# A change to a kernel

A Trainium2 kernel in Tile for eight cores. Each change is traced through the code before it is run; then its result is given, and at the end why.

## The inputs

From the reference program:

~~~python
D_MODEL = 1024
BATCH = 1
SEQ = 1024
DEPTH = 1
D_MIX = D_MODEL
ATT_HEADS = 8
ATT_HEAD_DIM = 64
ATT_WIDTH = ATT_HEADS * ATT_HEAD_DIM
DILATED_GROUPS = ((128, 1), (512, 4), (2048, 16))
ATT_BLOCK = 128
MLSTM_HEADS = 4
MLSTM_HEAD_DIM = 128
MLSTM_WIDTH = MLSTM_HEADS * MLSTM_HEAD_DIM
MLSTM_CHUNK = 64
MLSTM_CONV = 4
D_FF = 2816
FFN_CONV = 3
EPS = 1e-6
PROJ_WIDTH = 3 * ATT_WIDTH + 4 * MLSTM_WIDTH + 2 * MLSTM_HEADS
SPLITS = (ATT_WIDTH, 2 * ATT_WIDTH, 3 * ATT_WIDTH,
          3 * ATT_WIDTH + MLSTM_WIDTH, 3 * ATT_WIDTH + 2 * MLSTM_WIDTH,
          3 * ATT_WIDTH + 3 * MLSTM_WIDTH, 3 * ATT_WIDTH + 4 * MLSTM_WIDTH,
          3 * ATT_WIDTH + 4 * MLSTM_WIDTH + MLSTM_HEADS)
kernel_name = "hymba_dilated_mlstm_convffn"
_first_inputs = setup_float32
_narrow_inputs = setup_float32
~~~

The reference program's inputs, by name, type and shape, before any split over the cores:

~~~text
x: bfloat16 [1, 1024, 1024]
w_in: bfloat16 [1, 1024, 3592]
mlstm_conv_w: bfloat16 [1, 4, 1024]
mlstm_conv_b: bfloat16 [1, 1024]
mlstm_i_bias: bfloat16 [1, 4]
mlstm_f_bias: bfloat16 [1, 4]
att_out_norm_w: bfloat16 [1, 512]
mlstm_out_norm_w: bfloat16 [1, 512]
w_out: bfloat16 [1, 1024, 1024]
mixer_norm_w: bfloat16 [1, 1024]
ffn_norm_w: bfloat16 [1, 1024]
w_ffn_up: bfloat16 [1, 1024, 5632]
ffn_conv_w: bfloat16 [1, 3, 5632]
ffn_conv_b: bfloat16 [1, 5632]
w_ffn_down: bfloat16 [1, 2816, 1024]
final_norm_w: bfloat16 [1024]
~~~

## The kernel

This version passes the check below. Lines that stand in the diff are not repeated here, as marked.

~~~python
import math
from contextlib import ExitStack
import ml_dtypes
import numpy as np
import concourse.bass as bass
from concourse import mybir
ACTF = mybir.ActivationFunctionType
ALU = mybir.AluOpType
AX = mybir.AxisListType
BF = mybir.dt.bfloat16
F32 = mybir.dt.float32
GROUPS = [list(range(8))]
EPS = 1e-6
NEG = -1e30
def input_shard_spec():
    return {
        "mlstm_i_bias": (None, ("core_a", "core_b")),
        "mlstm_f_bias": (None, ("core_a", "core_b")),
    }
def _bf16_round(v):
    u = np.asarray(v, np.float32).view(np.uint32)
    r = ((u + 0x7FFF + ((u >> 16) & 1)) & 0xFFFF0000).astype(np.uint32)
    return r.view(np.float32)
def _bias_table():
    best = None
    for k in range(-400, 400):
        t = float(_bf16_round(np.float32(k / 256.0)))
        e = 0.0
        for m in (2.0, 3.0):
            e = max(e, abs(float(_bf16_round(np.float32(t + math.log(m)))) - (t + math.log(m))))
        if best is None or e < best[0]:
            best = (e, t)
    t = best[1]
    return [NEG, t, t + math.log(2.0), t + math.log(3.0)]
def _consts():
    tab = np.array(_bias_table(), np.float32)
    a = np.arange(128)
    q = np.zeros((128, 1024), np.float32)
    qt = np.zeros((128, 1024), np.float32)
    for c in range(8):
        d = (7 - c) * 128 + a[:, None] - a[None, :]
        cnt = ((d >= 0) & (d <= 128)).astype(int) + ((d >= 0) & (d <= 512) & (d % 4 == 0)) + ((d >= 0) & (d % 16 == 0))
        m = tab[cnt]
        q[:, c * 128:(c + 1) * 128] = m
        qt[:, c * 128:(c + 1) * 128] = m.T
    ident = np.eye(128, dtype=np.float32)
    sel = np.zeros((8, 8, 128), np.float32)
    for i in range(8):
        sel[i, i, :] = 1.0
    tri = np.triu(np.ones((8, 8), np.float32), 1)
    b = ml_dtypes.bfloat16
    cb = np.concatenate([ident, -ident, q, qt], axis=1).astype(b)
    return cb, ident, sel.reshape(8, 1024), tri
def kernel(tc, ins, outs):
    nc = tc.nc
    out = outs[0][0]
    x = ins["x"][0]
    w_in = ins["w_in"][0]
    w_out = ins["w_out"][0]
    w_up = ins["w_ffn_up"][0]
    w_dn = ins["w_ffn_down"][0]
    V_, S_, T_, G_ = nc.vector, nc.scalar, nc.tensor, nc.gpsimd
    ccb, cid, csel, ctri = _consts()
    cb_d = nc.inline_tensor(ccb, name="c_cb")
    id_d = nc.inline_tensor(cid, name="c_id")
    sel_d = nc.inline_tensor(csel, name="c_sel")
    tri_d = nc.inline_tensor(ctri, name="c_tri")
    pid = nc.partition_id()
    hid = pid // 2
    with ExitStack() as es:
        cp = es.enter_context(tc.sbuf_pool(name="cp", bufs=1))
        wk = es.enter_context(tc.sbuf_pool(name="wk", bufs=3))
        pp = es.enter_context(tc.psum_pool(name="pp", bufs=2))
        def bank(name):
            return pp.tile([128, 512], F32, name=name, tag="a", bufs=5)
        def small(shape, dt, name):
# ... lines 77 to 82 stand in the diff
        idb, nidb, bq, bqt = cbt[:, 0:128], cbt[:, 128:256], cbt[:, 256:1280], cbt[:, 1280:2304]
        vec = ct([64, 128], BF, "vec")
        vec2 = ct([8, 352], BF, "vec2")
        V_.memset(vec[:], 0.0)
        sy, ac = nc.sync, nc.scalar
        def load_x(i):
            sy.dma_start(X[:, i, :], x[i * 128:(i + 1) * 128, :])
        def load_w(eng, o, n, s):
            eng.dma_start(W[:, :, o:o + n], w_in[:, bass.ds(s, n)].rearrange("(k p) c -> p k c", p=128))
        load_x(0)
        ac.dma_start(vec[0:8, :], ins["mixer_norm_w"][0].rearrange("(k p) -> k p", p=128))
        sy.dma_start(cbt[:, 0:256], cb_d[:, 0:256])
# ... lines 95 to 109 stand in the diff
        tri = ct([8, 8], F32, "tri")
        sy.dma_start(tri[:], tri_d[:])
        cw = ins["mlstm_conv_w"][0].rearrange("j (e c) -> e j c", e=2)
# ... lines 113 to 129 stand in the diff
            sy.dma_start(vec2[4 * gv:4 * gv + 3, :], fw[:, bass.ds(gv * 2816 + pid * 352, 352)])
            sy.dma_start(vec2[4 * gv + 3:4 * gv + 4, :], fb[:, bass.ds(gv * 2816 + pid * 352, 352)])
        xown = ct([128, 1024], BF, "xown")
        for g in range(8):
            sy.dma_start(xown[g * 16:(g + 1) * 16, :], x[bass.ds(g * 128 + pid * 16, 16), :])
        WO = ct([128, 8, 1024], BF, "WO")
        sy.dma_start(WO[0:64], w_out[0:512, :].rearrange("(r p) c -> p r c", p=64))
        sy.dma_start(WO[64:128], w_out[512:1024, :].rearrange("(r p) c -> p r c", p=64))
        WU = ct([128, 8, 704], BF, "WU")
        sy.dma_start(WU[:, :, 0:352], w_up[:, bass.ds(pid * 352, 352)].rearrange("(k p) c -> p k c", p=128))
# ... lines 140 to 153 stand in the diff
        thO = ct([128, 8, 64], F32, "thO")
        Z = ct([128, 2, 8], F32, "Z")
# ... lines 156 to 215 stand in the diff
            gz = wk.tile([128, 2, 8], F32, name="gz", bufs=1)
            for u in range(2):
                V_.tensor_scalar(gz[:, u, :], Z[:, u, :], ibias[:, u:u + 1], None, op0=ALU.add)
            zf = gz[:, 1, :]
# ... lines 220 to 229 stand in the diff
            gr = wk.tile([8, 2, 128], F32, name="gr", bufs=1)
# ... lines 231 to 237 stand in the diff
            A = wk.tile([8, 128], F32, name="A", bufs=1)
# ... lines 239 to 255 stand in the diff
            Ac = wk.tile([128, 8], F32, name="Ac", bufs=1)
            V_.tensor_scalar(Ac[:], g5[:, 0, :], math.log(0.25 * 128 ** -0.5), None, op0=ALU.add)
            S_.activation(em[:, e * 4:e * 4 + 4], g5[:, 1, e * 4:e * 4 + 4], ACTF.Exp, scale=-1.0)
            Mb = bank("Mb")
            for l in range(4):
                i = e * 4 + l
                T_.matmul(Mb[:, l * 128:(l + 1) * 128], sel[:, i * 128:(i + 1) * 128], M[:], start=True, stop=True)
            for j in range(e * 4 + 4):
                lo = max(j * 128, e * 512)
                S_.activation(DT[:, j, lo:(e + 1) * 512], Mb[:, lo - e * 512:], ACTF.Exp, bias=Ac[:, j:j + 1], scale=-1.0)
# ... lines 266 to 274 stand in the diff
            T_.transpose(vp[:], vec[:], idb[0:64, 0:64])
# ... lines 276 to 300 stand in the diff
            n = (i + 1) * 128
            return [(c, min(c + 512, n)) for c in range(0, n, 512)]
        def att_tile(i):
            e, l = i // 4, i % 4
            n = (i + 1) * 128
            qs = slice(i * 128, (i + 1) * 128)
            prev = -3.0e38
            for (c, d) in chunks(i):
                Sb = bank("S")
                T_.matmul(Sb[:, 0:d - c], qT[:, qs], kT[:, c:d], start=True, stop=True)
                jk = wk.tile([128, 512], BF, name="jk", bufs=1)
                if d == n:
                    acc = m65[:, i, 64:65]
                else:
                    m1 = wk.tile([128, 1], F32, name="m1")
                    acc = m1[:]
                V_.tensor_tensor_reduce(out=jk[:, 0:d - c], in0=Sb[:, 0:d - c], in1=bq[:, 1024 - n + c:1024 - n + d],
                                        scale=1.0, scalar=prev, op0=ALU.add, op1=ALU.max, accum_out=acc)
                prev = acc
            yield
            mp = small([65, 128], F32, "mp")
            T_.matmul(mp[:], m65[:, i, :], nidb, start=True, stop=True)
            S_.copy(qT[64:65, qs], mp[64:65, :])
            yield
            PT = wk.tile([128, 8, 128], BF, name="PT", bufs=3)
            for (c, d) in chunks(i):
                ST = bank("ST")
                T_.matmul(ST[:, 0:d - c], idb, bqt[:, 1024 - n + c:1024 - n + d], start=True, stop=False)
                for j in range(c // 128, d // 128):
                    T_.matmul(ST[:, j * 128 - c:(j + 1) * 128 - c], kT[:, j * 128:(j + 1) * 128], qT[:, qs], start=False, stop=(j == d // 128 - 1))
                S_.activation(PT[:, c // 128:d // 128, :], ST[:, 0:d - c].rearrange("p (j t) -> p j t", t=128), ACTF.Exp)
            yield
            PM = wk.tile([128, 8, 128], BF, name="PM", bufs=2)
            for (c, d) in chunks(i):
                SM = bank("SM")
                for j in range(c // 128, d // 128):
                    T_.matmul(SM[:, j * 128 - c:(j + 1) * 128 - c], mqk[1][:, j * 128:(j + 1) * 128], mqk[0][:, qs], start=True, stop=True)
                V_.tensor_tensor(PM[:, c // 128:d // 128, :], SM[:, 0:d - c].rearrange("p (j t) -> p j t", t=128), DT[:, c // 128:d // 128, qs], ALU.mult)
            yield
            oa = small([128, 2, 65], F32, "oa")
            for j in range(i + 1):
                T_.matmul(oa[:, 0, :], PT[:, j, :], VV[:, j, 0, :], start=(j == 0), stop=(j == i))
            for j in range(i + 1):
                T_.matmul(oa[:, 1, :], PM[:, j, :], VV[:, j, 1, :], start=(j == 0), stop=(j == i))
            V_.tensor_copy(O4[e][:, l], oa[:])
# ... lines 346 to 352 stand in the diff
            d2 = wk.tile([128, 4, 2], F32, name="d2", bufs=1)
            V_.scalar_tensor_tensor(d2[:, :, 1], o[:, :, 1, 64], -1.0, em[:, e * 4:e * 4 + 4], op0=ALU.mult, op1=ALU.max)
            V_.tensor_tensor(d2[:, :, 1], o[:, :, 1, 64], d2[:, :, 1], ALU.max)
            V_.tensor_copy(d2[:, :, 0], o[:, :, 0, 64])
            V_.tensor_tensor(d2[:], d2[:], d2[:], ALU.mult)
# ... lines 358 to 368 stand in the diff
                (rv,) = cc.sems
                inc = cc.remote_dma_broadcast_einops(R1[e][:].bitcast(I32), Y[e][:].bitcast(I32), remote_sem=rv,
# ... lines 371 to 406 stand in the diff
                T_.matmul(po[:, dt * 64:(dt + 1) * 64], xown[:, ds_], idb[:, e * 64:(e + 1) * 64], start=(dt == 0), stop=False)
                for r in range(8):
                    T_.matmul(po[:, dt * 64:(dt + 1) * 64], WO[:, r, ds_], yT[:, r, :], start=False, stop=(r == 7 and dt == 7))
# ... lines 410 to 432 stand in the diff
                inc = cc.remote_dma_broadcast_einops(HT[e][:].rearrange("p r k t -> p r (k t)"), hT[e][:].rearrange("p k t -> p (k t)"),
                                                     remote_sem=rv, repeat="R p f -> S p R f")
                cc.wait_inc(rv, inc, acquire=[HT[e][:]])
        AR = ct([128, 9, 8, 64], BF, "AR", tag="W")
        RB = ct([128, 3, 8, 64], BF, "RB")
        AT = [[AR[:, 3 * e + c] for c in range(3)] for e in range(2)]
        RT = [[AR[:, 6 + c] for c in range(3)], [RB[:, c] for c in range(3)]]
        uc = ct([128, 6, 2], F32, "uc")
        def up(e, c):
            n = CN[c]
            ys = []
            for gv in range(2):
                pu = bank("pu")
                o = gv * 352 + c * 128
# ... lines 447 to 480 stand in the diff
            for c in range(3):
                n = CN[c]
                nc.sync.dma_start(WD[c][0:n], wdr[:, c * 128:c * 128 + n, :].rearrange("r p c -> p r c"))
        def down(e):
            pd = bank("pd")
            for c in range(3):
                n = CN[c]
                for r in range(8):
# ... lines 489 to 560 stand in the diff
~~~

## The check

Each version is built for the chip and then run in the instruction-level simulator with its race detector on. The run must end, and the outputs must be finite and agree with the reference within bounds. A version can fail by a data race, a semaphore race, a deadlock, NaN or inf, wrong values, a read of memory that it has not written, or a refusal by the build. The simulator fills memory that was never written with NaN and refuses most reads of bytes that still belong to an earlier tile. Tile gives a tile its slot at its first write; tiles of one tag take their slots in the order in which the code first writes them, while other ready work may be reordered; a deadlock over slots is found when the kernel is built.

## Change 1, to the kernel above

~~~diff
--- before.py
+++ after.py
@@ -77,6 +77,10 @@
             return pp.tile(shape, dt, name=name, tag="s", bufs=3)
         def ct(shape, dt, name, tag=None):
             return cp.tile(shape, dt, name=name, tag=tag or name)
+        mhalf = ct([128, 8], F32, "mhalf")
+        V_.memset(mhalf[:], -0.5)
+        warm = ct([128, 1], F32, "warm")
+        S_.activation(warm[:], mhalf[:, 0:1], ACTF.Exp)
         X = ct([128, 8, 1024], BF, "X")
         W = ct([128, 8, 578], BF, "W")
         cbt = ct([128, 2304], BF, "cbt")
@@ -95,15 +99,17 @@
         load_x(1)
         load_w(ac, 384, 64, 1024 + pid * 64)
         load_w(ac, 448, 64, 2560 + pid * 64)
+        load_x(2)
         load_w(ac, 512, 64, 3072 + pid * 64)
+        load_x(3)
         load_w(sy, 576, 1, 3584 + hid)
         load_w(sy, 577, 1, 3588 + hid)
-        load_x(2)
-        load_x(3)
+        idf = ct([128, 128], F32, "idf")
+        sy.dma_start(idf[:], id_d[:])
         load_w(sy, 0, 64, pid * 64)
         load_w(sy, 64, 64, 512 + pid * 64)
-        idf = ct([128, 128], F32, "idf")
-        sy.dma_start(idf[:], id_d[:])
+        load_w(sy, 128, 128, 1536 + hid * 128)
+        load_w(sy, 256, 128, 2048 + hid * 128)
         ibias = ct([128, 2], BF, "ibias")
         sy.dma_start(ibias[:, 0:1], ins["mlstm_i_bias"][0:1, 0:1].to_broadcast([128, 1]))
         sy.dma_start(ibias[:, 1:2], ins["mlstm_f_bias"][0:1, 0:1].to_broadcast([128, 1]))
@@ -113,17 +119,18 @@
         sy.dma_start(vec[24:28, :], cw[0, :, bass.ds(hid * 128, 128)])
         sy.dma_start(vec[28:32, :], cw[1, :, bass.ds(hid * 128, 128)])
         sy.dma_start(vec[32:34, :], ins["mlstm_conv_b"][0].rearrange("(e c) -> e c", e=2)[:, bass.ds(hid * 128, 128)])
-        load_w(sy, 128, 128, 1536 + hid * 128)
-        load_w(sy, 256, 128, 2048 + hid * 128)
-        sy.dma_start(cbt[:, 256:1280], cb_d[:, 256:1280])
         sel = ct([8, 1024], F32, "sel")
         sy.dma_start(sel[:], sel_d[:])
+        load_x(4)
+        load_x(5)
+        sy.dma_start(cbt[:, 256:1280], cb_d[:, 256:1280])
+        load_x(6)
+        load_x(7)
         sy.dma_start(cbt[:, 1280:], cb_d[:, 1280:])
-        for i in range(4, 8):
-            load_x(i)
         sy.dma_start(vec[8:16, :], ins["ffn_norm_w"][0].rearrange("(k p) -> k p", p=128))
         sy.dma_start(vec[16:24, 0:64], ins["att_out_norm_w"][0].rearrange("(k p) -> k p", p=64))
         sy.dma_start(vec[16:24, 64:128], ins["mlstm_out_norm_w"][0].rearrange("(k p) -> k p", p=64))
+        sy.dma_start(vec[40:48, :], ins["final_norm_w"][:].rearrange("(k p) -> k p", p=128))
         fw = ins["ffn_conv_w"][0]
         fb = ins["ffn_conv_b"]
         for gv in range(2):
@@ -140,14 +147,10 @@
         sy.dma_start(WU[:, :, 352:704], w_up[:, bass.ds(2816 + pid * 352, 352)].rearrange("(k p) c -> p k c", p=128))
         wdr = w_dn.rearrange("(r q) c -> r q c", q=352)
         CN = (128, 128, 96)
-        FN = ct([64, 1024], BF, "FN")
-        sy.dma_start(FN[:], ins["final_norm_w"][:].unsqueeze(0).to_broadcast([64, 1024]))
-        mhalf = ct([128, 8], F32, "mhalf")
-        V_.memset(mhalf[:], -0.5)
-        onesf = ct([64, 128], F32, "onesf")
+        onesf = ct([128, 128], F32, "onesf")
         V_.memset(onesf[:], 1.0)
-        ones1 = ct([128, 1], BF, "ones1")
-        V_.memset(ones1[:], 1.0)
+        onesb = ct([128, 128], BF, "onesb")
+        V_.memset(onesb[:], 1.0)
         xT = [ct([128, 8, 512], BF, f"xT{e}") for e in range(2)]
         VV = ct([128, 8, 2, 65], BF, "VV")
         V_.memset(VV[:, :, :, 64:65], 1.0)
@@ -156,60 +159,82 @@
         V_.memset(Z[:], 0.0)
         qT = ct([65, 1024], BF, "qT")
         kT = ct([65, 1024], BF, "kT")
-        V_.memset(kT[64:65, :], 1.0)
-        V_.memset(qT[64:65, :], 0.0)
+        G_.memset(kT[64:65, :], 1.0)
+        G_.memset(qT[64:65, :], 0.0)
         m65 = ct([128, 8, 65], BF, "m65")
-        V_.memset(m65[:], 0.0)
+        G_.memset(m65[:], 0.0)
         zero8 = ct([8, 128], F32, "zero8")
         V_.memset(zero8[:], 0.0)
         pm = ct([1, 9], F32, "pm")
         V_.memset(pm[:], 0.0)
+        I32 = mybir.dt.int32
+        def rsqrt(dst, v, shape, iters=3, twice=None):
+            p, n = shape
+            b = wk.tile([128, n], F32, name=f"nb{n}", bufs=1)
+            y = wk.tile([128, n], F32, name=f"ny{n}", bufs=1)
+            t = wk.tile([128, n], F32, name=f"nt{n}", bufs=1)
+            bi, yy, tt = b[0:p].bitcast(I32), y[0:p], t[0:p]
+            V_.tensor_scalar(bi, v.bitcast(I32), 1, None, op0=ALU.logical_shift_right)
+            V_.tensor_scalar(yy.bitcast(I32), bi, -1.0, float(0x5F3759DF), op0=ALU.mult, op1=ALU.add)
+            for it in range(iters):
+                V_.tensor_tensor(tt, yy, yy, ALU.mult)
+                V_.scalar_tensor_tensor(tt, tt, -0.5, v, op0=ALU.mult, op1=ALU.mult)
+                last = it == iters - 1
+                V_.scalar_tensor_tensor(dst if last else yy, tt, 1.5, yy, op0=ALU.add, op1=ALU.mult)
+                if last and twice is not None:
+                    V_.scalar_tensor_tensor(twice, tt, 1.5, yy, op0=ALU.add, op1=ALU.mult)
         V0 = ct([128, 8], F32, "V0")
         vp = small([128, 8], BF, "vp0")
         T_.transpose(vp[:], vec[0:8, :], idb[0:8, 0:8])
         V_.tensor_copy(V0[:], vp[:])
-        def fold(lo, hi):
+        def fold(eng, lo, hi):
             for k in range(8):
-                V_.tensor_scalar(W[:, k, lo:hi], W[:, k, lo:hi], V0[:, k:k + 1], None, op0=ALU.mult)
+                eng.tensor_scalar(W[:, k, lo:hi], W[:, k, lo:hi], V0[:, k:k + 1], None, op0=ALU.mult)
+        ssx = ct([128, 8], F32, "ssx")
+        rsx = ct([128, 8], F32, "rsx")
+        rsh = ct([128, 8], F32, "rsh")
+        rsB = [ct([128, 512], F32, f"rsB{e}", tag="rsB") for e in range(2)]
         def x_tile(i):
             e, l = i // 4, i % 4
-            sq = wk.tile([128, 1024], BF, name="sq", bufs=1)
-            ss = wk.tile([128, 1], F32, name="ss", bufs=8)
-            S_.activation(sq[:], X[:, i, :], ACTF.Square, accum_out=ss[:])
-            rs = wk.tile([128, 1], F32, name="rs", bufs=8)
-            V_.tensor_scalar(rs[:], ss[:], 1.0 / 1024, EPS, op0=ALU.mult, op1=ALU.add)
-            G_.tensor_tensor(rs[:], rs[:], mhalf[:, 0:1], ALU.pow)
-            xn = wk.tile([128, 1024], BF, name="xn", bufs=2)
-            V_.tensor_scalar(xn[:], X[:, i, :], rs[:], None, op0=ALU.mult)
             tp = small([128, 8, 128], BF, "tp")
             for k in range(8):
-                T_.transpose(tp[:, k, :], xn[:, k * 128:(k + 1) * 128], idb)
+                T_.transpose(tp[:, k, :], X[:, i, k * 128:(k + 1) * 128], idb)
             if e == 0:
                 V_.tensor_copy(xT[e][:, :, l * 128:(l + 1) * 128], tp[:])
             else:
                 S_.copy(xT[e][:, :, l * 128:(l + 1) * 128], tp[:])
-            yield
+            sq = wk.tile([128, 1024], BF, name="sq", bufs=1)
+            S_.activation(sq[:], X[:, i, :], ACTF.Square, accum_out=ssx[:, i:i + 1])
+            if i % 2 == 1:
+                c = slice(i - 1, i + 1)
+                V_.tensor_scalar(ssx[:, c], ssx[:, c], 1.0 / 1024, EPS, op0=ALU.mult, op1=ALU.add)
+                rsqrt(rsx[:, c], ssx[:, c], (128, 2))
+                V_.tensor_scalar(rsh[:, c], rsx[:, c], 0.5, None, op0=ALU.mult)
+        def tok_scale(e):
+            p = bank("rp")
+            for l in range(4):
+                dg = wk.tile([128, 128], F32, name="dg", bufs=2)
+                V_.tensor_scalar(dg[:], idf[:], rsx[:, e * 4 + l:e * 4 + l + 1], None, op0=ALU.mult)
+                T_.matmul(p[:, l * 128:(l + 1) * 128], onesf[:], dg[:], start=True, stop=True)
+            S_.copy(rsB[e][:], p[:])
         def tm_tile(i):
             e, l = i // 4, i % 4
             tm = small([128, 194], F32, "tm")
             for k in range(8):
                 T_.matmul(tm[:], xT[e][:, k, l * 128:(l + 1) * 128], W[:, k, 384:578], start=(k == 0), stop=(k == 7))
-            V_.tensor_copy(VV[:, i, :, 0:64], tm[:, 0:128].rearrange("p (u c) -> p u c", u=2))
-            S_.activation(thO[:, i, :], tm[:, 128:192], ACTF.Tanh, scale=0.5)
-            V_.tensor_copy(Z[:, :, i:i + 1], tm[:, 192:194].unsqueeze(2))
-            yield
+            r = rsx[:, i:i + 1]
+            V_.tensor_scalar(Z[:, :, i:i + 1], tm[:, 192:194].unsqueeze(2), r, None, op0=ALU.mult)
+            V_.tensor_scalar(VV[:, i, :, 0:64], tm[:, 0:128].rearrange("p (u c) -> p u c", u=2), r, None, op0=ALU.mult)
+            S_.activation(thO[:, i, :], tm[:, 128:192], ACTF.Tanh, scale=rsh[:, i:i + 1])
         def proj(p, e, lo, hi):
             for k in range(8):
                 T_.matmul(p[:], W[:, k, lo:hi], xT[e][:, k, :], start=(k == 0), stop=(k == 7))
-                if k == 3:
-                    yield
         def qk(e):
             p = bank("pq")
-            yield from proj(p, e, 0, 128)
+            proj(p, e, 0, 128)
             sl = slice(e * 512, (e + 1) * 512)
-            S_.activation(qT[0:64, sl], p[0:64, :], ACTF.Identity, scale=0.125)
-            V_.tensor_copy(kT[0:64, sl], p[64:128, :])
-            yield
+            V_.scalar_tensor_tensor(qT[0:64, sl], p[0:64, :], 0.125, rsB[e][0:64, :], op0=ALU.mult, op1=ALU.mult)
+            V_.tensor_tensor(kT[0:64, sl], p[64:128, :], rsB[e][64:128, :], ALU.mult)
         DT = ct([128, 8, 1024], BF, "DT")
         em = ct([128, 8], F32, "em")
         def gates(e):
@@ -220,10 +245,19 @@
             ga = wk.tile([128, 8], F32, name="ga", bufs=1)
             V_.scalar_tensor_tensor(ga[:], zf, -1.0, zf, op0=ALU.mult, op1=ALU.min)
             S_.activation(ga[:], ga[:], ACTF.Exp)
-            S_.activation(ga[:], ga[:], ACTF.Ln, bias=1.0)
+            y0 = wk.tile([128, 8], F32, name="y0", bufs=1)
+            V_.tensor_scalar(y0[:], ga[:], -0.251, 0.94, op0=ALU.mult, op1=ALU.add)
+            V_.tensor_tensor(y0[:], y0[:], ga[:], ALU.mult)
+            ey = wk.tile([128, 8], F32, name="ey", bufs=1)
+            S_.activation(ey[:], y0[:], ACTF.Exp)
+            nd = wk.tile([128, 2, 8], F32, name="nd", bufs=1)
+            V_.scalar_tensor_tensor(nd[:, 0, :], ga[:], 1.0, ey[:], op0=ALU.add, op1=ALU.subtract)
+            V_.scalar_tensor_tensor(nd[:, 1, :], ga[:], 1.0, ey[:], op0=ALU.add, op1=ALU.add)
+            V_.reciprocal(nd[:, 1, :], nd[:, 1, :])
+            V_.tensor_tensor(nd[:, 0, :], nd[:, 0, :], nd[:, 1, :], ALU.mult)
+            V_.scalar_tensor_tensor(y0[:], nd[:, 0, :], 2.0, y0[:], op0=ALU.mult, op1=ALU.add)
             lf = wk.tile([128, 8], F32, name="lf", bufs=1)
-            V_.scalar_tensor_tensor(lf[:], zf, 0.0, ga[:], op0=ALU.min, op1=ALU.subtract)
-            yield
+            V_.scalar_tensor_tensor(lf[:], zf, 0.0, y0[:], op0=ALU.min, op1=ALU.subtract)
             g1 = small([8, 2, 128], F32, "g1")
             T_.transpose(g1[:, 0, :], lf[:], idf[:])
             T_.transpose(g1[:, 1, :], gz[:, 0, :], idf[:])
@@ -231,7 +265,6 @@
             V_.tensor_copy(gr[:], g1[:])
             F = wk.tile([8, 128], F32, name="F", bufs=1)
             V_.tensor_tensor_scan(F[:], gr[:, 0, :], zero8[:], 0.0, ALU.add, ALU.add)
-            yield
             g2 = small([8, 1], F32, "g2")
             T_.matmul(g2[:], tri[:], F[:, 127:128], start=True, stop=True)
             V_.tensor_scalar(F[:], F[:], g2[:], None, op0=ALU.add)
@@ -239,17 +272,14 @@
             V_.tensor_tensor(A[:], gr[:, 1, :], F[:], ALU.subtract)
             M = wk.tile([8, 128], F32, name="M", bufs=1)
             V_.tensor_tensor_scan(M[:], zero8[:], A[:], 0.0, ALU.add, ALU.max)
-            yield
             g3 = small([1, 8], F32, "g3")
             T_.transpose(g3[:], M[:, 127:128], idf[0:8, 0:8])
             V_.tensor_tensor_scan(pm[:, 1:9], zero8[0:1, 0:8], g3[:], 0.0, ALU.add, ALU.max)
-            yield
             g4 = small([8, 1], F32, "g4")
             T_.transpose(g4[:], pm[:, 0:8], idf[0:1, 0:1])
             V_.tensor_scalar(M[:], M[:], g4[:], None, op0=ALU.max)
             fm = wk.tile([8, 128], F32, name="fm", bufs=1)
             V_.tensor_tensor(fm[:], F[:], M[:], ALU.add)
-            yield
             g5 = small([128, 2, 8], F32, "g5")
             T_.transpose(g5[:, 0, :], A[:], idf[0:8, 0:8])
             T_.transpose(g5[:, 1, :], fm[:], idf[0:8, 0:8])
@@ -266,9 +296,9 @@
                 if j >= e * 4:
                     d = DT[:, j, j * 128:(j + 1) * 128]
                     G_.affine_select(d, d, pattern=[[1, 128]], compare_op=ALU.is_ge, fill=0.0, base=0, channel_multiplier=-1)
-            yield
         mqk = [ct([128, 1024], BF, f"mqk{u}") for u in range(2)]
-        carry = [ct([128, 3], F32, f"mc{u}") for u in range(2)]
+        UH = ct([128, 2, 515], F32, "UH")
+        V_.memset(UH[:, :, 0:3], 0.0)
         VC = ct([128, 10], F32, "VC")
         def conv_weights():
             vp = small([128, 64], BF, "vp1")
@@ -276,25 +306,24 @@
             V_.tensor_copy(VC[:], vp[:, 24:34])
         def mixconv(e, u):
             p = bank("pc")
-            yield from proj(p, e, 128 + u * 128, 256 + u * 128)
+            proj(p, e, 128 + u * 128, 256 + u * 128)
             w = lambda j: VC[:, 4 * u + j:4 * u + j + 1]
+            U = UH[:, u, :]
+            if e == 1:
+                V_.tensor_copy(U[:, 0:3], U[:, 512:515])
+            V_.tensor_tensor(U[:, 3:515], p[:], rsB[e][:], ALU.mult)
             y = wk.tile([128, 512], F32, name="y")
-            S_.activation(y[:], p[:], ACTF.Identity, scale=w(3), bias=VC[:, 8 + u:9 + u])
+            S_.activation(y[:], U[:, 3:515], ACTF.Identity, scale=w(3), bias=VC[:, 8 + u:9 + u])
             for s in range(1, 4):
-                if u == 0:
-                    V_.scalar_tensor_tensor(y[:, s:], p[:, 0:512 - s], w(3 - s), y[:, s:], op0=ALU.mult, op1=ALU.add)
+                if u == 1 and s == 3:
+                    tp_ = wk.tile([128, 512], F32, name="tap", bufs=2)
+                    S_.activation(tp_[:], U[:, 0:512], ACTF.Identity, scale=w(0))
+                    G_.tensor_tensor(y[:], y[:], tp_[:], ALU.add)
                 else:
-                    tp_ = wk.tile([128, 512], F32, name="tap", bufs=2)
-                    S_.activation(tp_[:, 0:512 - s], p[:, 0:512 - s], ACTF.Identity, scale=w(3 - s))
-                    G_.tensor_tensor(y[:, s:], y[:, s:], tp_[:, 0:512 - s], ALU.add)
-                if e == 1:
-                    V_.scalar_tensor_tensor(y[:, 0:s], carry[u][:, 3 - s:3], w(3 - s), y[:, 0:s], op0=ALU.mult, op1=ALU.add)
-            if e == 0:
-                V_.tensor_copy(carry[u][:], p[:, 509:512])
+                    V_.scalar_tensor_tensor(y[:], U[:, 3 - s:515 - s], w(3 - s), y[:], op0=ALU.mult, op1=ALU.add)
             th = wk.tile([128, 512], F32, name="th", bufs=2)
             S_.activation(th[:], y[:], ACTF.Tanh, scale=0.5)
             V_.scalar_tensor_tensor(mqk[u][:, e * 512:(e + 1) * 512], th[:], 1.0, y[:], op0=ALU.add, op1=ALU.mult)
-            yield
         O4 = [ct([128, 4, 2, 65], F32, f"O4{e}") for e in range(2)]
         Y = [ct([128, 4, 130], BF, f"Y{e}") for e in range(2)]
         def chunks(i):
@@ -346,7 +375,7 @@
             yield
         def epilogue(e):
             o = O4[e]
-            sq = wk.tile([128, 4, 2, 64], F32, name="osq", bufs=1)
+            sq = wk.tile([128, 4, 2, 64], F32, name="osq", tag="tap", bufs=2)
             S_.activation(sq[:], o[:, :, :, 0:64], ACTF.Square)
             s2 = wk.tile([128, 4, 2], F32, name="s2", bufs=1)
             V_.tensor_reduce(s2[:], sq[:], axis=AX.X, op=ALU.add)
@@ -358,11 +387,10 @@
             V_.scalar_tensor_tensor(d2[:], d2[:], 64 * EPS, s2[:], op0=ALU.mult, op1=ALU.add)
             ra = wk.tile([128, 4], F32, name="ra", bufs=1)
             V_.tensor_scalar(ra[:], d2[:, :, 0], 1.0 / 64, None, op0=ALU.mult)
-            G_.tensor_tensor(ra[:], ra[:], mhalf[:, 0:4], ALU.pow)
+            rsqrt(ra[:], ra[:], (128, 4))
             V_.scalar_tensor_tensor(Y[e][:, :, 64:128], thO[:, e * 4:e * 4 + 4, :], 1.0, o[:, :, 1, 0:64], op0=ALU.add, op1=ALU.mult)
             V_.tensor_scalar(Y[e][:, :, 128:130].bitcast(F32), d2[:, :, 1:2], 1.0 / 128, None, op0=ALU.mult)
             V_.tensor_tensor(Y[e][:, :, 0:64], o[:, :, 0, 0:64], ra[:].unsqueeze(2).to_broadcast([128, 4, 64]), ALU.mult)
-        I32 = mybir.dt.int32
         R1 = [ct([64, 8, 130], BF, f"R1{e}") for e in range(2)]
         def exchange1(e):
             with tc.collective(replica_groups=GROUPS, shared_outs=[R1[e][:]], sems=1) as cc:
@@ -371,36 +399,38 @@
                                                      rearrange="R (S p) i f -> S (i p) R f", sizes={"S": 8, "p": 16})
                 cc.wait_inc(rv, inc, acquire=[R1[e][:]])
         VB = ct([128, 16], F32, "VB")
+        FNc = ct([128, 8], F32, "FNc")
         VF = [ct([128, 8], F32, f"VF{c}") for c in range(3)]
         def late_columns():
             vp = small([128, 64], BF, "vp2")
             T_.transpose(vp[:], vec[:], idb[0:64, 0:64])
             V_.tensor_copy(VB[:], vp[:, 8:24])
             V_.tensor_scalar(VB[64:128, 8:16], VB[64:128, 8:16], 0.5, None, op0=ALU.mult)
+            V_.tensor_copy(FNc[:], vp[:, 40:48])
+            for k in range(8):
+                G_.tensor_scalar(WU[:, k, :], WU[:, k, :], VB[:, k:k + 1], None, op0=ALU.mult)
             for c in range(3):
                 n = CN[c]
                 vp = small([128, 8], BF, "vp3")
                 T_.transpose(vp[0:n, :], vec2[:, c * 128:c * 128 + n], idb[0:8, 0:8])
                 V_.tensor_copy(VF[c][0:n, :], vp[0:n, :])
-        hres = [ct([128, 8, 64], F32, f"h{e}") for e in range(2)]
+        hres = [ct([128, 8, 64], F32, f"h{e}", tag=f"O4{e}") for e in range(2)]
         hT = [ct([128, 8, 64], BF, f"hT{e}") for e in range(2)]
         HT = [ct([128, 8, 8, 64], BF, f"HT{e}", tag=f"xT{e}") for e in range(2)]
         def outproj(e):
             r1 = R1[e]
             sp = r1[:, :, 128:130].bitcast(F32).rearrange("p (h u) o -> p h (u o)", u=2)
-            rs4 = wk.tile([64, 4, 2], F32, name="rs4", bufs=1)
-            V_.tensor_tensor(rs4[:, :, 0:1], sp[:, :, 0:1], sp[:, :, 1:2], ALU.add)
-            G_.tensor_tensor(rs4[:, :, 0:1], rs4[:, :, 0:1], mhalf[0:64, 0:4].unsqueeze(2), ALU.pow)
-            V_.tensor_copy(rs4[:, :, 1:2], rs4[:, :, 0:1])
+            rs4 = wk.tile([64, 4], F32, name="rs4", bufs=1)
+            V_.tensor_tensor(rs4[:].unsqueeze(2), sp[:, :, 0:1], sp[:, :, 1:2], ALU.add)
+            rs8 = wk.tile([64, 4, 2], F32, name="rs8", bufs=1)
+            rsqrt(rs8[:, :, 0], rs4[:], (64, 4), twice=rs8[:, :, 1])
             V_.tensor_tensor(r1[:, :, 64:128], r1[:, :, 64:128],
-                             rs4[:].rearrange("p h u -> p (h u)").unsqueeze(2).to_broadcast([64, 8, 64]), ALU.mult)
-            yield
+                             rs8[:].rearrange("p h u -> p (h u)").unsqueeze(2).to_broadcast([64, 8, 64]), ALU.mult)
             yp = small([128, 8, 64], BF, "yp")
             for r in range(8):
                 T_.transpose(yp[:, r, :], r1[:, r, 0:128], idb[0:64, 0:64])
             yT = wk.tile([128, 8, 64], BF, name="yT", bufs=1)
             V_.tensor_tensor(yT[:], yp[:], VB[:, 8:16].unsqueeze(2).to_broadcast([128, 8, 64]), ALU.mult)
-            yield
             po = bank("po")
             for dt in range(8):
                 ds_ = slice(dt * 128, (dt + 1) * 128)
@@ -410,23 +440,15 @@
             po3 = po[:].rearrange("p (d t) -> p d t", t=64)
             sq = wk.tile([128, 8, 64], BF, name="hsq", bufs=1)
             S_.activation(sq[:], po3, ACTF.Square)
-            V_.tensor_copy(hres[e][:], po3)
-            yield
-            st = small([64, 1], F32, "st")
+            st = small([128, 64], F32, "st")
             for dt in range(8):
-                T_.matmul(st[:], sq[:, dt, :], ones1[:], start=(dt == 0), stop=(dt == 7))
-            hw = wk.tile([128, 8, 64], F32, name="hw", tag="osq", bufs=1)
-            V_.tensor_tensor(hw[:], po3, VB[:, 0:8].unsqueeze(2).to_broadcast([128, 8, 64]), ALU.mult)
-            hr = wk.tile([64, 1], F32, name="hr")
-            V_.tensor_scalar(hr[:], st[:], 1.0 / 1024, EPS, op0=ALU.mult, op1=ALU.add)
-            G_.tensor_tensor(hr[:], hr[:], mhalf[0:64, 0:1], ALU.pow)
-            rd = wk.tile([64, 64], F32, name="rd", bufs=1)
-            V_.tensor_scalar(rd[:], idf[0:64, 0:64], hr[:], None, op0=ALU.mult)
-            yield
-            rb = small([128, 64], F32, "rb")
-            T_.matmul(rb[:], onesf[:], rd[:], start=True, stop=True)
-            V_.tensor_tensor(hT[e][:], hw[:], rb[:].unsqueeze(1).to_broadcast([128, 8, 64]), ALU.mult)
-            yield
+                T_.matmul(st[:], onesb[:], sq[:, dt, :], start=(dt == 0), stop=(dt == 7))
+            hv = wk.tile([128, 64], F32, name="hv", bufs=1)
+            V_.tensor_scalar(hv[:], st[:], 1.0 / 1024, EPS, op0=ALU.mult, op1=ALU.add)
+            rb = wk.tile([128, 64], F32, name="rb", bufs=1)
+            rsqrt(rb[:], hv[:], (128, 64), iters=2)
+            V_.tensor_tensor(hT[e][:], po3, rb[:].unsqueeze(1).to_broadcast([128, 8, 64]), ALU.mult)
+            S_.copy(hres[e][:], po3)
         def exchange2(e):
             with tc.collective(replica_groups=GROUPS, shared_outs=[HT[e][:]], sems=1) as cc:
                 (rv,) = cc.sems
@@ -447,34 +469,31 @@
                 for k in range(8):
                     T_.matmul(pu[0:n, :], WU[:, k, o:o + n], HT[e][:, :, k, :].rearrange("d r (i p) -> d i r p", p=16),
                               start=(k == 0), stop=(k == 7))
-                    if k == 3:
-                        yield
                 w = lambda j: VF[c][0:n, 4 * gv + j:4 * gv + j + 1]
                 u = uc[0:n, 2 * c + gv, :]
                 y = wk.tile([128, 512], F32, name="y")
                 S_.activation(y[0:n, :], pu[0:n, :], ACTF.Identity, scale=w(2), bias=w(3))
-                for s in range(1, 3):
-                    V_.scalar_tensor_tensor(y[0:n, s:], pu[0:n, 0:512 - s], w(2 - s), y[0:n, s:], op0=ALU.mult, op1=ALU.add)
+                yb = wk.tile([128, 512], BF, name="yb", bufs=4)
+                for s in (1, 2):
+                    d = y if s == 1 else yb
+                    V_.scalar_tensor_tensor(d[0:n, s:], pu[0:n, 0:512 - s], w(2 - s), y[0:n, s:], op0=ALU.mult, op1=ALU.add)
                     if e == 1:
-                        V_.scalar_tensor_tensor(y[0:n, 0:s], u[:, 2 - s:2], w(2 - s), y[0:n, 0:s], op0=ALU.mult, op1=ALU.add)
+                        V_.scalar_tensor_tensor(d[0:n, 0:s], u[:, 2 - s:2], w(2 - s), y[0:n, 0:s], op0=ALU.mult, op1=ALU.add)
                 if e == 0:
+                    V_.tensor_copy(yb[0:n, 0:2], y[0:n, 0:2])
                     V_.tensor_copy(u, pu[0:n, 510:512])
-                ys.append(y)
-                if gv == 0:
-                    yield
-            sg = wk.tile([128, 512], F32, name="th", bufs=2)
+                ys.append(yb)
+            sg = wk.tile([128, 512], BF, name="sg", bufs=2)
             S_.activation(sg[0:n, :], ys[0][0:n, :], ACTF.Silu)
             nat = lambda t: t[0:n, :].rearrange("q (i s p) -> q i s p", i=4, s=8)
             V_.tensor_tensor(AT[e][c][0:n].rearrange("q s (i p) -> q i s p", p=16), nat(sg), nat(ys[1]), ALU.mult)
         def ffn_up(e):
-            for c in range(3):
-                yield from up(e, c)
-                n = CN[c]
-                with tc.collective(replica_groups=GROUPS, shared_outs=[RT[e][c][0:n]], sems=1) as cc:
-                    (rv,) = cc.sems
-                    inc = cc.remote_dma_broadcast_einops(RT[e][c][0:n], AT[e][c][0:n], remote_sem=rv, rearrange="R q S t -> S q R t")
-                    cc.wait_inc(rv, inc, acquire=[RT[e][c][0:n]])
-                yield
+            with tc.collective(replica_groups=GROUPS, shared_outs=[RT[e][c][0:CN[c]] for c in range(3)], sems=3, stream="up") as cc:
+                for c in range(3):
+                    up(e, c)
+                    n = CN[c]
+                    inc = cc.remote_dma_broadcast_einops(RT[e][c][0:n], AT[e][c][0:n], remote_sem=cc.sems[c], rearrange="R q S t -> S q R t")
+                    cc.wait_inc(cc.sems[c], inc, acquire=[RT[e][c][0:n]])
         OA = [ct([64, 8, 1024], BF, f"OA{e}", tag=("DT", "WO")[e]) for e in range(2)]
         WD = [ct([128, 8, 1024], BF, f"WD{c}", tag=("WD0", "WD1", "X")[c]) for c in range(3)]
         def load_wd():
@@ -489,72 +508,76 @@
                     for dt in range(8):
                         T_.matmul(pd[:, dt * 64:(dt + 1) * 64], WD[c][0:n, r, dt * 128:(dt + 1) * 128], RT[e][c][0:n, r, :],
                                   start=(c == 0 and r == 0 and dt == 0), stop=(c == 2 and r == 7 and dt == 7))
-                    yield
             f = wk.tile([128, 8, 64], F32, name="f", tag="tap", bufs=2)
             V_.tensor_tensor(f[:], pd[:].rearrange("p (d t) -> p d t", t=64), hres[e][:], ALU.add)
-            fs = wk.tile([64, 2], F32, name="fs")
-            fts = []
-            for hf in range(2):
-                ft = bank("ft")
-                for dt in range(4):
-                    T_.transpose(ft[0:64, dt * 128:(dt + 1) * 128], f[:, hf * 4 + dt, :], idf[:])
-                fq = wk.tile([64, 512], BF, name="fq", bufs=2)
-                S_.activation(fq[:], ft[0:64, :], ACTF.Square, accum_out=fs[:, hf:hf + 1])
-                fts.append(ft)
-            fr = wk.tile([64, 1], F32, name="fr")
-            V_.tensor_tensor(fr[:], fs[:, 0:1], fs[:, 1:2], ALU.add)
-            V_.tensor_scalar(fr[:], fr[:], 1.0 / 1024, EPS, op0=ALU.mult, op1=ALU.add)
-            G_.tensor_tensor(fr[:], fr[:], mhalf[0:64, 0:1], ALU.pow)
-            O = wk.tile([64, 1024], BF, name="O", tag="PM", bufs=2)
-            for hf in range(2):
-                sl = slice(hf * 512, (hf + 1) * 512)
-                V_.scalar_tensor_tensor(O[:, sl], fts[hf][0:64, :], fr[:], FN[:, sl], op0=ALU.mult, op1=ALU.mult)
-            with tc.collective(replica_groups=GROUPS, shared_outs=[OA[e][:]], sems=1) as cc:
+            sq = wk.tile([128, 8, 64], BF, name="hsq", bufs=1)
+            S_.activation(sq[:], f[:], ACTF.Square)
+            fs = small([64, 1], F32, "fs")
+            for dt in range(8):
+                T_.matmul(fs[:], sq[:, dt, :], onesb[:, 0:1], start=(dt == 0), stop=(dt == 7))
+            fb_ = wk.tile([128, 8, 64], BF, name="fb", tag="yT", bufs=1)
+            V_.tensor_tensor(fb_[:], f[:], FNc[:].unsqueeze(2).to_broadcast([128, 8, 64]), ALU.mult)
+            ft = small([64, 8, 128], BF, "ft")
+            for dt in range(8):
+                T_.transpose(ft[:, dt, :], fb_[:, dt, :], idb)
+            fv = wk.tile([64, 1], F32, name="fv", bufs=1)
+            V_.tensor_scalar(fv[:], fs[:], 1.0 / 1024, EPS, op0=ALU.mult, op1=ALU.add)
+            fr = wk.tile([64, 1], F32, name="fr", bufs=1)
+            rsqrt(fr[:], fv[:], (64, 1))
+            O = wk.tile([64, 8, 128], BF, name="O", tag="PM", bufs=2)
+            S_.activation(O[:, 0:4], ft[:, 0:4], ACTF.Identity, scale=fr[:])
+            V_.tensor_scalar(O[:, 4:8], ft[:, 4:8], fr[:], None, op0=ALU.mult)
+            with tc.collective(replica_groups=GROUPS, shared_outs=[OA[e][:]], sems=1, stream="out") as cc:
                 (rv,) = cc.sems
-                inc = cc.remote_dma_broadcast_einops(OA[e][:], O[:], remote_sem=rv, repeat="R p f -> S p R f")
+                inc = cc.remote_dma_broadcast_einops(OA[e][:], O[:].rearrange("p d t -> p (d t)"), remote_sem=rv, repeat="R p f -> S p R f")
                 cc.wait_inc(rv, inc, acquire=[OA[e][:]])
             ov = out.rearrange("(e i r p) c -> e i p r c", e=2, i=4, r=8)
             for i in range(4):
                 (nc.sync if i % 2 == 0 else nc.scalar).dma_start(ov[e, i], OA[e][i * 16:(i + 1) * 16])
-            yield
-        tasks = {}
-        def go(*names):
-            for nm in names:
-                cnt = None
-                if "*" in nm:
-                    nm, cnt = nm.split("*")
-                    cnt = 99 if cnt == "" else int(cnt)
-                if nm not in tasks:
-                    k, *args = nm.split(".")
-                    tasks[nm] = makers[k](*[int(v) for v in args])
-                for _ in range(cnt or 1):
-                    if next(tasks[nm], "end") == "end":
-                        break
-        makers = {"tp": x_tile, "tm": tm_tile, "pq": qk, "pc": mixconv, "g": gates, "at": att_tile,
-                  "op": outproj, "up": ffn_up, "dn": down}
-        with tc.manual_schedule(engines={mybir.EngineType.PE}):
-            go("tp.0")
-            fold(384, 578)
-            go("tp.1", "tm.0", "tp.2", "tm.1", "tp.3", "tm.2", "tm.3")
-            fold(0, 384)
-            conv_weights()
-            go("g.0", "pq.0*2", "g.0", "pc.0.0", "g.0", "pc.0.0", "g.0", "pc.0.1", "g.0", "pc.0.1", "tp.4", "g.0")
-            go("at.0", "at.1", "tp.5", "at.0*2", "at.2", "tm.4", "at.1*2", "at.3", "tp.6", "tm.5", "at.2*2", "tp.7", "tm.6",
-               "at.0", "tm.7", "at.1", "at.0", "at.3*2")
-            load_wd()
-            go("g.1", "at.2", "at.1", "pq.1*2", "at.3", "at.2", "at.3")
-            epilogue(0)
-            exchange1(0)
-            late_columns()
-            go("g.1", "pc.1.0", "g.1", "pc.1.0", "g.1", "pc.1.1", "g.1", "pc.1.1", "g.1")
-            go("at.4", "at.5", "op.0", "at.4*2", "op.0", "at.6", "at.5*2", "op.0", "at.4", "op.0", "at.7", "at.4", "at.6*2", "op.0")
-            exchange2(0)
-            go("at.5*2", "at.7", "at.6*2", "at.7", "up.0", "at.7", "up.0", "at.7")
-            epilogue(1)
-            exchange1(1)
-            go("up.0*5", "op.1", "op.1", "up.0", "op.1", "up.0", "op.1", "up.0", "op.1")
-            exchange2(1)
-            go("up.0*")
-            go("dn.0*24")
-            go("up.1*")
-            go("dn.0*", "dn.1*")
+        hp = tc.high_priority
+        def attend(tiles):
+            gens = {i: att_tile(i) for i in tiles}
+            a = tiles[0]
+            for i, st in ((0, 1), (1, 1), (0, 2), (2, 1), (1, 2), (0, 1), (3, 1), (2, 2), (1, 1), (0, 1), (3, 2), (2, 1), (1, 1), (3, 1), (2, 1), (3, 1)):
+                for _ in range(st):
+                    next(gens[a + i])
+        for i in range(4):
+            x_tile(i)
+        fold(V_, 384, 578)
+        fold(G_, 0, 384)
+        for i in range(4):
+            tm_tile(i)
+        with hp():
+            gates(0)
+        tok_scale(0)
+        conv_weights()
+        qk(0)
+        mixconv(0, 0)
+        mixconv(0, 1)
+        for i in range(4, 8):
+            x_tile(i)
+            tm_tile(i)
+        tok_scale(1)
+        load_wd()
+        attend(range(0, 4))
+        epilogue(0)
+        exchange1(0)
+        with hp():
+            gates(1)
+        late_columns()
+        qk(1)
+        mixconv(1, 0)
+        mixconv(1, 1)
+        with hp():
+            outproj(0)
+        exchange2(0)
+        attend(range(4, 8))
+        epilogue(1)
+        exchange1(1)
+        ffn_up(0)
+        with hp():
+            outproj(1)
+        exchange2(1)
+        down(0)
+        ffn_up(1)
+        down(1)
~~~

### Trace

1. Hunks in order.
 - Head: `mhalf` moves up, and a `warm` Exp is added.
 - Loads: `load_x`, `load_w`, `idf` and `sel` are reordered; `vec[40:48]` gains the final norm.
 - `FN` and `ones1` go, `onesf` grows to [128, 128], `onesb` is new. The `kT`, `qT` and `m65` memsets move to GpSimd.
 - `rsqrt` (tags nb, ny, nt) is new; `ssx`, `rsx`, `rsh` are [128, 8] F32, and `rsB` has two tiles on one tag.
 - `x_tile` transposes raw `X`; the token scale moves into `tm_tile`, `qk` and `mixconv`.
 - `gates`: Ln becomes an Exp and a division. `UH` replaces `carry`.
 - Epilogue and out-projection: pow becomes `rsqrt`; `osq` joins tag tap, and `hres` takes tags O40 and O41.
 - `late_columns` folds `VB` into `WU`.
 - FFN: `yb`, and one collective with three semaphores on stream "up".
 - `down`: statistics by matmul, `fb_` on tag yT, output on stream "out".
 - Schedule: the `go` lists become plain calls, `attend` and `high_priority`.

2. Loads. Does `fold` or a transpose use a row not yet loaded? `V0` reads `vec[0:8]`, loaded by the `ac.dma_start`, and `idb`, loaded by `cbt[:, 0:256]`. All of `W` columns 0 to 577 are loaded above the folds. `idf` is loaded before `tok_scale` and `gates`. Tile orders these by data dependency, so this closes. For `vec[40:48]`, the memset of `vec` comes first, the DMA writes 8 rows, and `vp[:, 40:48]` in `late_columns` reads those 8 columns.

3. `rsqrt`. Are the operands legal? The shift takes int32 in and out. The second line works through fp32 arithmetic, which the Trainium skill calls inexact beyond 2^24 on VectorE; that costs only low bits of a Newton seed. With `n` = 2 the tags are nb2, ny2 and nt2. All operands lie in SBUF, and `b`, `y` and `t` are written before they are read.

4. The token scale, written in `x_tile`: `S_.activation(sq[:], X[:, i, :], ACTF.Square, accum_out=ssx[:, i:i + 1])`, then `if i % 2 == 1:` with `c = slice(i - 1, i + 1)`, `rsqrt(rsx[:, c], ssx[:, c], (128, 2))` and the `rsh[:, c]` scale. By hand: i=0 writes `ssx` column 0 only. i=1 writes `rsx` and `rsh` columns 0 and 1. i=2 writes no `rsx`; i=3 writes columns 2 and 3. i=4 and i=6 write no `rsx`; i=5 writes 4 and 5; i=7 writes 6 and 7.

5. The readers in `tm_tile`: `r = rsx[:, i:i + 1]`, used as the scalar of the `Z` and `VV` writes, and `scale=rsh[:, i:i + 1]` for `thO`. Is every column written before its reader in code order? For the first half, four `x_tile` calls run in one loop, then `tm_tile(0)` to `tm_tile(3)` in another, so columns 0 to 3 exist. That half closes.

6. The second half reads `for i in range(4, 8):` with `x_tile(i)` and `tm_tile(i)` in the same body. The trips are as follows.
 - i=4: `x_tile(4)` writes `xT[1]` and `ssx` column 4, and skips the `if`. `tm_tile(4)` then reads `rsx[:, 4:5]` and `rsh[:, 4:5]`.
 - i=5: `x_tile(5)` writes columns 4 and 5, one trip too late for column 4; `tm_tile(5)` is served.
 - i=6: the same miss on column 6.
 - i=7: served.

7. Could another line fill column 4 first? `rsx = ct([128, 8], F32, "rsx")` and `rsh` have no memset in their hunk, and each has its own tag, so no earlier tile lies there under that name. The only printed writers are the two lines under the `if`. Could scheduling move the write ahead of the read? No: Tile follows code order for conflicting accesses, so the later write of `rsx[:, 4:6]` is write-after-read against `tm_tile(4)` and is held behind it. `high_priority` surrounds `gates` and `outproj` only. The read of unwritten bytes therefore happens on every schedule.

8. Its effect: `tm_tile(4)` multiplies by the NaN fill, so `Z[:, :, 4]`, `VV[:, 4]` and `thO[:, 4]` become NaN. The second `gates` and `attend(range(4, 8))` would spread it. The read itself precedes any of this.

9. Shared slots. `rsB0` and `rsB1` share one slot: `qk(0)` and both `mixconv(0, ·)` precede `tok_scale(1)`, so this closes. `hres[e]` has 2048 bytes against 2080 for `O4[e]`, and is first written after `epilogue(e)`. `WD[2]` on X is loaded after `x_tile(7)`. `OA[0]` on DT follows the last attention tile.

10. `attend`. Each tile has five yields. Adding the steps gives tile 0: 1+2+1+1 = 5, and the same sum for tiles 1, 2 and 3. PT3 is first written after tile 0's fifth step, so three PT slots suffice; PM2 also comes after that step. No cycle shows.

11. PSUM. `ft` [64, 8, 128] BF is 2048 bytes, one bank; `fs` and `ft` take two of three "s" slots. Tags of 5 and 3 make 8 banks. GpSimd's new operations (`tap` add, `WU` fold, memsets) touch SBUF only, which fits the skill's PSUM page.

12. FFN. For e=0, `yb[0:n, 0:2]` is copied from `y` and `yb[:, 2:]` is written by s=2; for e=1 the carry fills 0 and 1. All 512 columns are written. The three collective steps use separate `cc.sems[c]`; the builder's stream handling is not printed, and nothing there contradicts the code.

13. Weighing: the slots, stage counts and banks close. The read of `rsx[:, 4:5]` and `rsh[:, 4:5]` in `tm_tile(4)`, before `x_tile(5)` writes them, is certain and early. The forecast is a failure by a read of never-written memory; the simulator may report it through the NaN that fills those bytes.

Verdict before the run: it reads memory that it has not written, or goes out of bounds (chance of passing: 4 in 100).

### Result

The version read memory that it had not written, or went out of bounds.

~~~text
concourse.bass_interp.WorkerFailure: Worker process crashed during simulation: 1 (exit code 1), 2 (exit code 1), 3 (exit code 1), 4 (exit code 1), 5 (exit code 1), 6 (exit code 1), 7 (exit code 1), 8 (exit code 1)
Worker 1 raised RuntimeError: Attempt to read data for sbuf tensor rsx_202 (id: 34) accessed memory that's uninitialized
(The other workers' errors are in this exception's `raised`, and on stderr.)
~~~

## Trying a fix

Step 6 found this fault: its read of `rsx[:, 4:5]` by `tm_tile(4)`, before `x_tile(5)` fills column 4, is worker 1's uninitialized read of `rsx_202`. The suffix 202 is the build's label. Splitting the loop mends column 6 and `rsh` too.

~~~diff
--- before.py
+++ after.py
@@ -557,4 +557,5 @@
         for i in range(4, 8):
             x_tile(i)
+        for i in range(4, 8):
             tm_tile(i)
         tok_scale(1)
~~~

Columns 4 to 7 of `rsx` and `rsh` are now written before any `tm_tile` of the second half reads them, as in the first half. No tile or slot is added, and `tp` and `tm` still rotate through the same three PSUM slots without a cycle. The risk left is a fault that the early crash hid, in the new collectives on streams "up" and "out" or in the changed numerics. A pass is likely. Chance of passing: 80 in 100.

The patched version passed the check.

The run confirms the cause: with the loop split, the read of `rsx` is accepted and no second fault shows; the patched version was not run on a chip. The patch cures the fault and keeps the paired `rsqrt`. In code order it puts `tm_tile(4)` behind `x_tile(6)` and `x_tile(7)` too, whose columns it does not read, so it gives up some interleaving. Filling one column per trip in `x_tile` would also serve, without the pairing.

## Why change 1 failed

The deciding rule, that a `tensor_scalar` read of unwritten SBUF is refused, comes from the check's text and the message. Before the change each `x_tile` made its own scale `rs` and normalized its tile before the transposes, so `tm_tile` read no shared column. A chip would be harmed too (not run): by the code it would scale tiles 4 and 6 by whatever bytes lie there.

The trace in hindsight. The cause reached is the real one. Steps 4 to 7 decided it: step 4 found the writes only on odd trips, step 6 ran trips 4 to 7, and step 7 excluded another writer and a reordering. Step 8 is false for this run: it has `tm_tile(4)` compute with the NaN fill, but the read was refused. Step 11 is loose: it calls the `tap` add new to GpSimd, which already did it before the change, and leaves out `fold(G_, 0, 384)`; both touch SBUF only, so its conclusion stands.

Recounted: `hres` is 8·64·4 = 2048 bytes, `O4` is 4·2·65·4 = 2080, and each tile in `attend` sums to 5 steps.

The patched version passes, so the slots, banks and stages of steps 9 to 12 raise no objection there. Step 12 rested partly on builder stream handling that is not printed.

To carry over. When a per-tile computation is batched so that it runs only on odd trips, check that every consumer of the even tile comes, in code order, after the odd trip that writes its column.
